# A change to a kernel

A Trainium2 kernel in Tile. Each change is traced through the code before it is run; then its result is given, and at the end why.

## The inputs

From the reference program:

~~~python
D_MODEL = 1024
BATCH = 1
SEQ = 1024
DEPTH = 2
SB_HEADS = 8
SB_HEAD_DIM = 64
SB_WIDTH = SB_HEADS * SB_HEAD_DIM
RET_HEADS = 4
RET_HEAD_DIM = 128
RET_WIDTH = RET_HEADS * RET_HEAD_DIM
EVEN_IN = 3 * SB_WIDTH + 4 * RET_WIDTH
GLA_HEADS = 4
GLA_DK = 128
GLA_DV = 256
GLA_K_WIDTH = GLA_HEADS * GLA_DK
GLA_V_WIDTH = GLA_HEADS * GLA_DV
GLA_GATE_RANK = 16
GLA_GATE_TAU = 16.0
ODD_IN = 2 * GLA_K_WIDTH + 2 * GLA_V_WIDTH + GLA_GATE_RANK
D_FF = 2816
CONV_WIDTH = 3
Q_BLOCK = 128
RET_CHUNK = 128
GLA_CHUNK = 64
ROPE_BASE = 10000.0
EPS = 1e-6
N_EVEN = (DEPTH + 1) // 2
N_ODD = DEPTH // 2
kernel_name = "hybrid_stickbreak_retention_gla_convffn"
_drawn_inputs = setup_inputs
def setup_inputs(seed: int = 0) -> dict:
    key = jax.random.key(seed)
    ks = jax.random.split(key, 20)
    f32 = jnp.float32
    def nrm(k, shape, scale):
        return jax.random.normal(k, shape, f32) * scale
    return {
        'x': nrm(ks[0], (BATCH, SEQ, D_MODEL), 1.0),
        'mix_norm_g': 1.0 + nrm(ks[1], (DEPTH, D_MODEL), 0.02),
        'even_w_in': nrm(ks[2], (N_EVEN, D_MODEL, EVEN_IN), D_MODEL ** -0.5),
        'sb_q_gain': 1.0 + nrm(ks[3], (N_EVEN, SB_HEAD_DIM), 0.02),
        'sb_k_gain': 1.0 + nrm(ks[4], (N_EVEN, SB_HEAD_DIM), 0.02),
        'ret_out_gain': 1.0 + nrm(ks[5], (N_EVEN, RET_HEAD_DIM), 0.02),
        'even_w_out': nrm(ks[6], (N_EVEN, SB_WIDTH + RET_WIDTH, D_MODEL), (SB_WIDTH + RET_WIDTH) ** -0.5),
        'odd_w_in': nrm(ks[7], (N_ODD, D_MODEL, ODD_IN), D_MODEL ** -0.5),
        'gla_w_alpha': nrm(ks[8], (N_ODD, GLA_GATE_RANK, GLA_K_WIDTH), GLA_GATE_RANK ** -0.5),
        'gla_b_alpha': nrm(ks[9], (N_ODD, GLA_K_WIDTH), 0.1),
        'gla_out_gain': 1.0 + nrm(ks[10], (N_ODD, GLA_DV), 0.02),
        'odd_w_out': nrm(ks[11], (N_ODD, GLA_V_WIDTH, D_MODEL), GLA_V_WIDTH ** -0.5),
        'ffn_norm_g': 1.0 + nrm(ks[12], (DEPTH, D_MODEL), 0.02),
        'ffn_w_up': nrm(ks[13], (DEPTH, D_MODEL, 2 * D_FF), D_MODEL ** -0.5),
        'ffn_conv_w': nrm(ks[14], (DEPTH, CONV_WIDTH, D_FF), CONV_WIDTH ** -0.5),
        'ffn_conv_b': nrm(ks[15], (DEPTH, D_FF), 0.01),
        'ffn_w_down': nrm(ks[16], (DEPTH, D_FF, D_MODEL), D_FF ** -0.5),
    }
def setup_inputs(seed=0):
    import zlib
    import numpy as np
    out = dict(_drawn_inputs(seed))
    spreads = {}
    factors = {'sb_q_gain': 8.0,
     'sb_k_gain': 8.0,
     'ret_out_gain': 4.598,
     'gla_b_alpha': 2.909,
     'gla_out_gain': 6.198,
     'ffn_norm_g': 2.784,
     'ffn_conv_b': 7.837}
    for name, (base, spread) in spreads.items():
        noise = np.random.default_rng([zlib.crc32(name.encode()), seed]).standard_normal(out[name].shape)
        drawn = base * np.exp(spread * noise) if base else spread * noise
        out[name] = __import__('jax').numpy.asarray(drawn.astype(out[name].dtype))
    for name, factor in factors.items():
        out[name] = (out[name] * factor).astype(out[name].dtype)
    return out
~~~

## The kernel

This version passes the check below. Parts that the changes do not touch are left out, as marked.

~~~python
import contextlib
import functools
import itertools
import numpy as np
import concourse.bass as bass
import concourse.tile as tile
from concourse import mybir
F32 = mybir.dt.float32
F32R = mybir.dt.float32r
BF16 = mybir.dt.bfloat16
AF = mybir.ActivationFunctionType
ALU = mybir.AluOpType
PSUM = bass.MemoryType.PSUM
P = 128
T = 1024
D = 1024
NC = 8
NF = 22
EPS = 1e-6
HALVES = (slice(0, 512), slice(512, 1024))
class Trunk:
    def __init__(self, nc, tc, a, out):
        self.nc, self.tc, self.a, self.out = nc, tc, a, out
    ORDER = (1, 2, 6, 7, 5, 4, 3)
    def op(self, p):
        return [self.big[p >= 12].tile([P, 512], F32R, tag=f"s{p}{t}", name="op", bufs=1) for t in "hl"]
    def pj(self, name, tag="pj"):
        return self.psum.tile([P, 512], F32, tag=tag, name=name, bufs=2)
    def stat(self, name, tag="st"):
        return self.psum.tile([P, 512], F32, tag=tag, name=name, bufs=1)
    def silu(self, out, x, back):
        nc, tc = self.nc, self.tc
        with tc.high_priority():
            i = nc.scalar.activation(out, x, AF.Silu)
            if back:
                with tc.issue_after(i.ins):
                    nc.scalar.preload_act_table_set("natural_log_exp_and_others")
    def load_weight(self, src, cols=D):
        parts = []
        for o in range(0, cols, 512):
            n = min(512, cols - o)
            raw = self.wp.tile([P, 512], F32, tag="wr", name="wr", bufs=6)[:, :n]
            self.nc.sync.dma_start(raw, src[:, o:o + n])
            parts.append(raw)
        return parts
    def operand(self, x, engine=None):
        nc = self.nc
        n = x.shape[1]
        hi = self.wp.tile([P, 512], F32R, tag="wh", name="wh", bufs=6)[:, :n]
        self.last_hi = nc.scalar.copy(hi, x).ins
        lo = self.wp.tile([P, 512], F32R, tag="wl", name="wl", bufs=6)[:, :n]
        self.last_lo = (engine or nc.gpsimd).tensor_tensor(lo, x, hi.bitcast(F32), op=ALU.subtract).ins
        return hi, lo
    def split_weight(self, src, cols=D):
        return [self.operand(raw) for raw in self.load_weight(src, cols)]
    def unit(self, ps, ops, half, c, m=P, last=NC - 1):
        nc = self.nc
        s = HALVES[half]
        per = NC // len(ops)
        hi, lo = ops[c // per]
        w = slice((c % per) * m, (c % per + 1) * m)
# ... lines 62 to 75 stand in the diff
        for hs in halves:
            for c in range(NC):
# ... lines 78 to 91 stand in the diff
                tb = 2 * tp + k
                o = ps[:, k * 256:(k + 1) * 256]
                t = slice(tb * P, (tb + 1) * P)
                for c in range(NC):
                    hi, lo = ws[c // 2]
                    w = slice((c % 2) * 256, (c % 2 + 1) * 256)
# ... lines 98 to 103 stand in the diff
                                     scale=self.rstd_tok[:, tb:tb + 1])
            yield
    def mean(self, name, x, hi, lo):
        nc = self.nc
        nc.scalar.copy(hi, x)
        nc.vector.tensor_tensor(lo, x, hi.bitcast(F32), op=ALU.subtract)
        ps = self.stat(name)
        nc.tensor.matmul(ps, self.ones_r, hi, start=True, stop=False)
        nc.tensor.matmul(ps, self.ones_r, lo, start=False, stop=True)
        return ps
    def rsqrt(self, out, mean, tmp, k=1.0):
        nc = self.nc
        nc.scalar.activation(out, mean, AF.Ln, scale=k, bias=self.eps)
        nc.scalar.activation(out, out, AF.Exp, scale=-0.5)
        nc.vector.scalar_tensor_tensor(tmp, mean, EPS / k, out, op0=ALU.add, op1=ALU.mult)
        nc.vector.scalar_tensor_tensor(tmp, tmp, -0.5 * k, out, op0=ALU.mult, op1=ALU.mult)
        nc.vector.scalar_tensor_tensor(out, tmp, 1.5, out, op0=ALU.add, op1=ALU.mult)
    def rms(self, pool, mean, n, eps, tag):
        nc = self.nc
        r = pool.tile([P, n], F32, tag=tag, name="rms", bufs=2)
        if isinstance(eps, float):
            nc.vector.tensor_scalar(r, mean, eps, None, op0=ALU.add)
        else:
            nc.vector.tensor_tensor(r, mean, eps.broadcast_to([P, n]), op=ALU.add)
        nc.gpsimd.tensor_tensor(r, r, self.mhalf.broadcast_to([P, n]), op=ALU.pow)
        return r
    def spread(self, ps, r):
        for j in range(r.shape[1]):
            self.nc.tensor.transpose(ps[:, j * P:(j + 1) * P], r[:, j:j + 1].broadcast_to([P, P]), self.ident)
    def norm_begin(self, pool, bufs=1, tags=("ssum0", "ssum1", "nsq")):
# ... lines 134 to 137 left out
    def square_sum(self, h, on_pool=False, add_on_pool=False, halves=(0, 1)):
        nc = self.nc
        add = (nc.gpsimd if add_on_pool else nc.vector).tensor_tensor
        for i in halves:
            s, ssum = HALVES[i], self.ssum[i]
# ... lines 143 to 146 left out
            if self.ntmp is None:
# ... lines 148 to 155 left out
            add(ssum, ssum, sq, op=ALU.add)
    def norm_chunk(self, c, h, gi, **kw):
# ... lines 158 to 160 left out
        g = self.gains[:, gi * NC + c:gi * NC + c + 1]
        hi = self.xs.tile([P, T], F32R, tag="xs", name="xhi", bufs=16)
        nc.scalar.activation(hi, h, AF.Copy, scale=g)
        lo = self.xs.tile([P, T], F32R, tag="xs", name="xlo", bufs=16)
        nc.vector.scalar_tensor_tensor(lo, h, g, hi.bitcast(F32), op0=ALU.mult, op1=ALU.subtract)
        self.xhi.append(hi)
        self.xlo.append(lo)
        self.square_sum(h, **kw)
    def norm_half(self, c, h, gi, half):
        nc = self.nc
        s = HALVES[half]
        if c not in self.xhi:
            self.xhi[c], self.xlo[c] = [self.xs.tile([P, T], F32R, tag="xs", name="x", bufs=16) for _ in range(2)]
        g = self.gains[:, gi * NC + c:gi * NC + c + 1]
        nc.scalar.activation(self.xhi[c][:, s], h[:, s], AF.Copy, scale=g)
        nc.vector.scalar_tensor_tensor(self.xlo[c][:, s], h[:, s], g, self.xhi[c][:, s].bitcast(F32),
                                       op0=ALU.mult, op1=ALU.subtract)
        self.square_sum(h, add_on_pool=True, halves=(half,))
    def norm_end(self):
        nc = self.nc
        ps = self.stat("pt")
        for tb in range(NC):
            nc.tensor.matmul(ps[:, tb:tb + 1], self.ssum[tb // 4][:, tb % 4 * P:(tb % 4 + 1) * P],
                             self.ones_d[:, 0:1], start=True, stop=True)
        self.rstd_tok = self.rms(self.cp, ps[:, :NC], NC, EPS, "rstdt")
        self.rstd = self.cp.tile([P, T], F32, tag="rstd", name="rstd", bufs=1)
        for i, (s, tag) in enumerate(zip(HALVES, ("O", "st"))):
            ps = self.stat("pn", tag)
            self.spread(ps, self.rstd_tok[:, 4 * i:4 * i + 4])
            nc.scalar.copy(self.rstd[:, s], ps)
    def out_left(self, wsrc, d, get, engine, early):
# ... lines 192 to 199 left out
        def add(o, a, b, op=ALU.subtract):
            nc.gpsimd.tensor_tensor(raw[o], raw[a], raw[b], op=op)
        def sums():
# ... lines 203 to 205 left out
            add("21", "11", "21")
            add("s2", "22", "21")
        load("11")
        if early:
            sums()
            yield
        yield operand("11")
        load("12")
        if early:
            add("11", "s2", "11", ALU.add)
            yield
        yield operand("12")
        if not early:
            sums()
        yield operand("s2")
        yield operand("21")
        if not early:
            add("11", "s2", "11", ALU.add)
        yield operand("11")
        yield operand("22")
        add("12", "12", "s2")
        yield operand("12")
    def out_lefts(self, wsrc, ds, n, engine=None, early=False):
        def get(i):
            def f(k):
                if i == 0 and k != "s2" and engine is None and not early:
# ... lines 232 to 235 left out
        ops = [self.out_left(wsrc, d, get(i), engine, early) for i, d in enumerate(ds)]
        made = [[], []]
        for _ in range(n):
            for i in range(2):
                made[i].append(next(ops[i]))
        return [itertools.chain(m, o) for m, o in zip(made, ops)]
    def out_sum(self, cat, k, c, engine):
        i, j = c, c + 4
        t1, t2 = HALVES
# ... lines 245 to 250 left out
    def out_hi(self, cat, k, c):
        i, j = c, c + 4
        b = cat[i if k in (1, 5, 7) else j][:, HALVES[k in (3, 5, 6)]]
        if k not in self.right[c]:
            self.right[c][k] = self.op(self.slot[c, k])
        return self.nc.scalar.copy(self.right[c][k][0], b).ins
    def out_lo(self, cat, k, c, engine):
        i, j = c, c + 4
        b = cat[i if k in (1, 5, 7) else j][:, HALVES[k in (3, 5, 6)]]
# ... lines 260 to 270 left out
    def out_first(self, cat, res, norm, mm, gate):
# ... lines 272 to 274 left out
        self.right = [{} for _ in range(4)]
# ... lines 276 to 287 left out
        with tc.manual_schedule(engines=self.MANUAL):
            for c in range(4):
                sm(5, c, g)
            next(norm)
            for _ in mm:
                pass
            for c in range(4):
                H(1, c)
            next(norm)
            for c in range(4):
                L(1, c, g if c == 3 else v)
            for _ in norm:
                pass
# ... lines 301 to 303 left out
            next(group)
# ... lines 305 to 323 left out
    def out_group(self, ds, ops, h, res, part, cs=range(4)):
        nc = self.nc
        t1, t2 = HALVES
        banks = {}
        begin = {}
        def product(bank, k):
            lefts = [next(o) for o in ops]
            start = (bank, 0) not in banks
            if start:
                for p in range(2):
                    banks[bank, p] = self.pj("out", {"x": "z", "y": "T", "z": "pj"}[bank])
            order = [(p, c) for c in cs for p in range(2)] if part and k == 1 else \
                [(p, c) for p in range(2) for c in cs]
            for p, c in order:
                ps = banks[bank, p]
                (hi, lo), (bh, bl) = lefts[p], self.right[c][k]
                w = slice(c * P, (c + 1) * P)
# ... lines 341 to 343 left out
        def sums(block, bank, end):
            for p, d in enumerate(ds):
                d, s = d + (4 if block[0] == "2" else 0), HALVES[block[1] == "2"]
                if (block, p) not in begin:
                    begin[block, p] = h[d][:, s] if not part else \
                        self.rr.tile([P, 512], F32, tag="rr", name="rr", bufs=8)
                    nc.sync.dma_start(begin[block, p], res[d][:, s])
                x = begin[block, p]
                i = nc.vector.tensor_tensor(h[d][:, s] if end else x, banks[bank, p], x, op=ALU.add)
                self.last_sum = i.ins
        product("x", 1)
        yield
        sums("11", "x", False)
        yield
# ... lines 358 to 362 left out
        yield
# ... lines 364 to 367 left out
        yield
        product("x", 5)
        sums("22", "x", True)
        product("z", 4)
        sums("21", "z", True)
        product("x", 3)
        sums("12", "x", True)
    def sb_qk(self, gain, pool, key):
        nc = self.nc
        ts = [self.lp.tile([P, T], F32R, tag="L", name="qk", bufs=10) for _ in range(2 + key)]
        rows = slice(0, 64), slice(64, 128)
        def evac(half, ps):
            s = HALVES[half]
# ... lines 381 to 392 stand in the diff
            for hd in range(2):
                own, other = rows[hd], rows[1 - hd]
                t = ts[hd][own, s]
                nc.scalar.copy(t, e[0][own])
                low = ts[2][own, s] if key else ts[hd][other, s]
                nc.gpsimd.tensor_tensor(low, e[0][own], t.bitcast(F32), op=ALU.subtract)
                if key:
                    nc.scalar.copy(ts[hd][other, s], t)
# ... lines 401 to 457 stand in the diff
        def evac(half, ps):
            s = HALVES[half]
            t = pool.tile([P, 512], F32, tag="e0", name="e0", bufs=2)
            u = pool.tile([P, 512], F32, tag="e1", name="e1", bufs=2)
            nc.vector.tensor_tensor(t, ps, self.cos[:, s], op=ALU.mult)
# ... lines 463 to 470 stand in the diff
        dcol = self.cols[:, 20 + h:21 + h]
        gch = float((1.0 - 2.0 ** (-5 - h)) ** 128)
        kz = self.lp.tile([P, T], F32, tag="L", name="kz", bufs=10)
        for s in HALVES:
            tp = self.psum.tile([P, 512], F32, tag="T", name="kzT", bufs=2)
            for j in range(4):
                o = s.start + j * P
                nc.tensor.transpose(tp[:, j * P:(j + 1) * P], k[:, o:o + P], self.ident)
            nc.scalar.activation(kz[:, s], tp, AF.Copy, scale=zeta)
        state = None
        for half, s in enumerate(HALVES):
            sc = self.psum.tile([P, 512], F32, tag="T", name="sc", bufs=2)
            for j in range(4):
# ... lines 484 to 486 left out
            nc.vector.scalar_tensor_tensor(
                st.rearrange("p (a b) -> p a b", b=P), sc.rearrange("p (a b) -> p a b", b=P), dcol,
                self.causal.unsqueeze(1).broadcast_to([P, 4, P]), op0=ALU.mult, op1=ALU.mult)
            ob = self.psum.tile([P, 512], F32, tag="O", name="ro", bufs=1)
            for j in range(4):
                n = half * 4 + j
                js = slice(j * P, (j + 1) * P)
                ns = slice(n * P, (n + 1) * P)
                vn = v[:, n, vc:vc + P]
                nc.tensor.matmul(ob[:, js], vn, st[:, js], start=True, stop=(n == 0))
                if n > 0:
                    nc.tensor.matmul(ob[:, js], state, q[:, ns], start=False, stop=True)
                if n < NC - 1:
                    cb = self.psum.tile([P, 512], F32, tag="z", name="cb", bufs=2)[:, :P]
# ... lines 501 to 504 left out
                    else:
                        nc.vector.scalar_tensor_tensor(new, state, gch, cb, op0=ALU.mult, op1=ALU.add)
                    state = new
            if h == 3 and half == 1:
                sq, o = [com.tile([P, 512], F32, tag="e1", name="e1", bufs=2) for _ in range(2)]
            else:
                sq, o = [pool.tile([P, 512], F32, tag=t, name=t, bufs=1) for t in ("e3", "e5")]
            nc.scalar.activation(sq, ob, AF.Square)
            nc.scalar.activation(o, ob, AF.Copy, scale=self.cols[:, 2:3])
            def norm(s=s, sq=sq, o=o):
# ... lines 515 to 517 left out
                yield
                r = self.rms(pool, ps[:, :4], 4, self.epsxi[:, h:h + 1], "r4")
                yield
# ... lines 521 to 527 left out
            if half == 0:
                for _ in norm():
                    pass
        return norm()
    def gate(self, src, cat, res, pool, norm):
        nc = self.nc
        ps = [self.pj("pj") for _ in range(2)]
        ops = self.split_weight(src)
        self.lefts = self.out_lefts(self.a["wo_e"], (0, 1), 2)
        def mms():
            for c in (0, *range(NC - 1, 0, -1)):
                for half in range(2):
                    self.unit(ps[half], ops, half, c, last=1)
                yield
        mm = mms()
        for _ in range(3):
            next(mm)
        u = [None, None]
        def evac(half, step):
            s = HALVES[half]
            if step == 0:
                t = pool.tile([P, 512], F32, tag="e0", name="e0", bufs=2)
                nc.vector.tensor_tensor(t, ps[half], self.rstd[:, s], op=ALU.mult)
                u[half] = t
                i = nc.scalar.activation(t, t, AF.Silu)
                if half == 1:
                    with self.tc.issue_after(i.ins):
                        nc.scalar.preload_act_table_set("natural_log_exp_and_others")
                return i.ins
            else:
                return nc.vector.tensor_tensor(cat[7][:, s], cat[7][:, s], u[half], op=ALU.mult).ins
        return self.out_first(cat, res, norm, mm, evac)
    def mixer_constants(self, pool, even=True):
# ... lines 561 to 564 left out
        self.ones8 = pool.tile([P, 1], F32, name="ones8")
        self.zeros = pool.tile([P, 1], F32, name="zeros")
        self.ident_bf = pool.tile([P, P], BF16, name="ident_bf")
        self.mneg = pool.tile([P, P], BF16, name="mneg")
        neg = self.wp.tile([P, 512], F32, tag="wr", name="neg", bufs=6)[:, :P]
        nc.sync.dma_start(neg, a["con"][:, 2 * P:])
        nc.vector.tensor_copy(self.ident_bf, self.ident)
        nc.vector.tensor_copy(self.mneg, neg)
        nc.vector.memset(self.bd, 0.0)
        nc.vector.memset(self.bd[0:64, 0:1], 1.0 / 64)
        nc.vector.memset(self.bd[64:128, 1:2], 1.0 / 64)
        nc.vector.memset(self.ones8, 1.0 / 128)
        nc.vector.memset(self.zeros, 0.0)
# ... lines 578 to 614 stand in the diff
                nc.sync.dma_start(self.sin, a["rope"][1])
# ... lines 616 to 646 stand in the diff
        return cat, group
    def gla_block(self, d, half, h):
        c, g = d % 4, self.gains[:, 2 * NC + d:2 * NC + d + 1]
        s = HALVES[half]
        if (d >= 4, half) != (False, 1):
            k = {(False, 0): 1, (True, 0): 2, (True, 1): 3}[d >= 4, half]
            self.direct(c, k, h[:, s], g)
        if (d >= 4, half) == (False, 1):
            self.late.append((h, half))
        else:
            self.square_sum(h, add_on_pool=(d >= 4) != (half == 1), halves=(half,))
    def direct(self, c, k, x, g):
        nc = self.nc
        hi, lo = self.right[c][k] = self.op(self.slot[c, k])
        nc.scalar.activation(hi, x, AF.Copy, scale=g)
        nc.vector.scalar_tensor_tensor(lo, x, g, hi.bitcast(F32), op0=ALU.mult, op1=ALU.subtract)
    def gla_split(self, k, c, x, engine):
        nc = self.nc
        hi, lo = self.right[c][k] = self.op(self.slot[c, k])
        i = nc.scalar.copy(hi, x)
        engine.tensor_tensor(lo, x, hi.bitcast(F32), op=ALU.subtract)
        return i.ins
    def gla_mixed(self, cs, h, keep=()):
        nc = self.nc
        t1, t2 = HALVES
        t = {}
        for i, c in enumerate(cs):
            ga, gb = [self.gains[:, 2 * NC + d:2 * NC + d + 1] for d in (c, c + 4)]
# ... lines 675 to 680 left out
        yield
# ... lines 682 to 688 left out
        for c in cs:
            z, w = t[c][2], h[c + 4][:, t1]
            gb = self.gains[:, 2 * NC + c + 4:2 * NC + c + 5]
            nc.vector.scalar_tensor_tensor(w, w, gb, z, op0=ALU.mult, op1=ALU.subtract)
            self.gla_split(4, c, w, nc.vector)
    def pair_raw(self, u, v):
        raw = {}
        for k, src, s in (("11", u, 0), ("21", v, 0), ("22", v, 1), ("12", u, 1)):
            raw[k] = self.load_weight(src[:, s * 512:(s + 1) * 512], 512)[0]
        return raw
    def project_pair(self, u, v, fin, pool, s2, ahead=False):
        nc = self.nc
        ops = self.up_operands(self.pair_raw(u, v), s2)
        if ahead:
            ops = iter(list(ops))
        banks = {}
        def product(bank, k):
            hi, lo = next(ops)
            start = bank not in banks
            if start:
                banks[bank] = self.psum.tile([P, 512], F32, tag="T" if bank == "z" else "pj", name="pp", bufs=2)
            ps = banks[bank]
            for c in range(4):
                bh, bl = self.right[c][k]
                w = slice(c * P, (c + 1) * P)
# ... lines 714 to 717 left out
        def add(x, y):
            nc.vector.tensor_tensor(y, x, y, op=ALU.add)
            return y
        p, p2, p7 = [pool.tile([P, 512], F32, tag=t, name=t, bufs=1) for t in ("p", "p2", "p7")]
        nc.scalar.copy(p, product("x", 1))
        yield
        fin("11", add(product("y", 2), p))
        yield
        nc.scalar.copy(p2, product("x", 6))
        yield
        nc.scalar.copy(p7, product("z", 7))
        yield
        fin("22", add(product("x", 5), p7))
        yield
        fin("21", add(product("z", 4), p2))
        yield
        fin("12", product("x", 3))
        yield
    def value_operands(self, hp, s):
        a = self.a
        cs = slice(s * 512, (s + 1) * 512)
        u, v = a["wod_v"][2 * hp], a["wod_v"][2 * hp + 1]
        raw = {}
        for k, src in (("11", u[0]), ("21", v[0]), ("22", v[1]), ("12", u[1])):
            raw[k] = self.load_weight(src[:, cs], 512)[0]
        return self.up_operands(raw, self.wp.tile([P, 512], F32, tag="wr", name="ws", bufs=6))
    def gla_values(self, s, ops, vt):
        nc = self.nc
        banks = {}
        def product(bank, k):
            hi, lo = next(ops)
            start = bank not in banks
            if start:
                tag = {"x": "pj", "y": "z", "z": "T"}[bank]
                banks[bank] = [self.psum.tile([P, 512], F32, tag=tag, name="pv", bufs=2) for _ in range(2)]
            for i in range(4):
                ps = banks[bank][i // 2][:, (i % 2) * 256:(i % 2 + 1) * 256]
                t = slice(i * P, (i + 1) * P)
                for j in range(2):
                    bh, bl = self.right[2 * s + j][k]
                    w = slice(j * 256, (j + 1) * 256)
# ... lines 759 to 762 left out
        def out(bank, t, cols, first=False):
            for i in range(4):
# ... lines 765 to 767 left out
                if first and s == 0:
                    nc.scalar.copy(o, ps)
                else:
                    nc.vector.tensor_tensor(o, ps, o, op=ALU.add)
        product("x", 1)
        out("x", 0, 0, True)
        yield
        product("y", 2)
        out("y", 0, 0)
        yield
        product("x", 6)
        out("x", 0, 1, True)
        yield
        product("z", 7)
        out("z", 1, 1, True)
        yield
        product("x", 5)
        out("x", 1, 1)
        yield
        product("z", 4)
        out("z", 0, 1)
        yield
        product("x", 3)
        out("x", 1, 0, True)
    def gla_decay(self, h, ga, pool, fac):
        nc = self.nc
        bias = self.cols[:, 8 + h:9 + h]
        eq, ek = [self.ap.tile([P, T], F32, tag="ac", name=n, bufs=8) for n in ("eq", "ek")]
        for s in HALVES:
            ps = self.stat("al", ("st", "O")[s.start > 0])
            nc.tensor.matmul(ps, self.walpha[:, h * P:(h + 1) * P], ga[:, s], start=True, stop=True)
            l, sp = eq[:, s], ek[:, s]
            nc.scalar.activation(l, ps, AF.Abs, bias=bias)
            nc.vector.tensor_scalar(sp, ps, bias, 0.0, op0=ALU.add, op1=ALU.min)
            nc.scalar.activation(l, l, AF.Exp, scale=-1.0)
            nc.scalar.activation(l, l, AF.Ln, bias=1.0)
            nc.vector.tensor_tensor(sp, l, sp, op=ALU.subtract)
            nc.vector.tensor_tensor_scan(sp, self.reset, sp, 0.0, op0=ALU.mult, op1=ALU.add)
        sp3 = ek.rearrange("p (a b) -> p a b", b=P)
        nc.vector.tensor_tensor(fac[:, :7], sp3[:, :7, 127], sp3[:, :7, 63], op=ALU.subtract)
        nc.vector.tensor_tensor(fac[:, :7], fac[:, :7], sp3[:, 1:, 63], op=ALU.add)
        nc.scalar.activation(fac[:, :7], fac[:, :7], AF.Exp, scale=-1.0 / 16)
        mid = pool.tile([P, NC], F32, tag="mid", name="mid", bufs=2)
        nc.vector.tensor_copy(mid, sp3[:, :, 63])
        nc.vector.tensor_tensor(sp3, sp3, mid.unsqueeze(2).broadcast_to([P, NC, P]), op=ALU.subtract)
        nc.scalar.activation(eq, ek, AF.Exp, scale=-1.0 / 16)
        nc.scalar.activation(ek, ek, AF.Exp, scale=1.0 / 16)
        nc.vector.tensor_tensor(eq, eq, self.rstd, op=ALU.mult)
        nc.gpsimd.tensor_tensor(ek, ek, self.rstd2, op=ALU.mult)
        return eq, ek
    def gla_qk(self, h, eq, ek, pool, s2):
        nc = self.nc
        def fin(block, x):
            s = HALVES[block in ("12", "22")]
            if block[0] == "1":
                nc.vector.scalar_tensor_tensor(eq[:, s], x, float(128.0 ** -0.5), eq[:, s], op0=ALU.mult, op1=ALU.mult)
            else:
                nc.vector.tensor_tensor(ek[:, s], x, ek[:, s], op=ALU.mult)
        for _ in self.project_pair(self.a["wod_t"][h], self.a["wod_t"][4 + h], fin, pool, s2):
            pass
    def gla_gates(self, h, o, pool, s2, later=None):
        nc = self.nc
        def fin(block, x):
            s = HALVES[block in ("12", "22")]
            c = o[block[0] == "2"]
            t = pool.tile([P, 512], F32, tag="p", name="p", bufs=1) if block == "12" else x
            nc.vector.tensor_tensor(t, x, self.rstd[:, s], op=ALU.mult)
# ... lines 835 to 844 left out
    def gla_attend(self, h, q, k, v, fac, pool):
# ... lines 846 to 848 left out
        cat = [self.ap.tile([P, T], F32, tag="ac", name="go", bufs=8) for _ in range(2)]
        for s in HALVES:
            tp = self.psum.tile([P, 512], F32, tag="z", name="gkT", bufs=2)
# ... lines 852 to 856 left out
        for half, s in enumerate(HALVES):
            sc = self.psum.tile([P, 512], F32, tag="T", name="gsc", bufs=2)
# ... lines 859 to 865 left out
            ob = [self.psum.tile([P, 512], F32, tag="z", name="go", bufs=2) for _ in range(2)]
            for j in range(4):
                n = half * 4 + j
                js = slice(j * P, (j + 1) * P)
# ... lines 870 to 877 left out
                    cb = self.psum.tile([P, 512], F32, tag="O", name="gcb", bufs=1)[:, :256]
# ... lines 879 to 902 left out
    def odd_mixer(self, start, dec, outs, res):
        nc, tc, a = self.nc, self.tc, self.a
        def pool(name, side="left"):
            return tc.alloc_tile_pool(name=name, bufs=1, side=side, reuse_waits="tile")
        h, first, mixed, keep = start
# ... lines 908 to 922 left out
        for _ in mixed:
            pass
        for _ in self.gla_values(0, first, v[0]):
            pass
        t2_hi = self.t2_hi
        for i, (x, half) in enumerate(self.late):
# ... lines 929 to 938 left out
        for _ in self.gla_mixed((2, 3), h):
# ... lines 940 to 950 left out
        nc.vector.tensor_tensor(self.rstd2, self.rstd, self.rstd, op=ALU.mult)
        decay_input()
        work = self.gla_values(1, ops, v[0])
# ... lines 954 to 974 left out
        for h in range(4):
# ... lines 976 to 980 left out
            if h == 2:
                v.append(self.vp.tile([P, NC, 512], F32, tag="v", name="gv", bufs=1))
# ... lines 983 to 996 left out
        cat = []
# ... lines 998 to 1003 left out
        old, self.slot = self.right, dict(zip([(c, k) for k in (1, 2, 3, 6, 7, 5, 4) for c in range(4)], free))
# ... lines 1005 to 1012 left out
        def end():
# ... lines 1014 to 1116 left out
    def ffn_mixed(self, cs, h, gi, tmp):
# ... lines 1118 to 1139 left out
        for c in cs:
# ... lines 1141 to 1143 left out
            last = split(c, 4, z, v)
# ... lines 1145 to 1165 left out
    def ffn_up(self, layer, j, pools, gout, stores, first=None, mid=None, stats=None):
# ... lines 1167 to 1222 left out
    GROUPS = (3, 3, 3, 2)
# ... lines 1224 to 1226 left out
    def load_a(self, g, k, m):
# ... lines 1228 to 1230 left out
        src = self.a["wdn"][self.dlayer, j + (k in ("12", "22"))]
# ... lines 1232 to 1237 left out
    def load_b(self, g, k, m):
# ... lines 1239 to 1241 left out
        src = self.gsp[j + (k in ("21", "22"))]
# ... lines 1243 to 1296 left out
    def ffn_down(self, h, after, before_last):
        nc = self.nc
        steps = [(g, k) for g in range(len(self.GROUPS)) for k in self.ORDER]
# ... lines 1300 to 1303 left out
        def multiply(g, k, m, n):
            start, end = m == 0 and k in (1, 2, 7), m == self.GROUPS[g] - 1
# ... lines 1306 to 1343 left out
    def layer(self, cat, group, wout, res, gi, layer, after, final, gsp):
        nc, tc = self.nc, self.tc
        def pool(name, side="left", space=None):
            kw = {} if space is None else {"space": space}
            return tc.alloc_tile_pool(name=name, bufs=1, side=side, reuse_waits="tile", **kw)
# ... lines 1349 to 1367 left out
        begin = self.last_sum
        for _ in self.out_group((2, 3), self.out_lefts(wout, (2, 3), 0, nc.vector), h, res, False):
# ... lines 1370 to 1403 left out
        first = [ops, mid, lambda: self.norm_end()]
# ... lines 1405 to 1473 left out
        first = itertools.chain([next(ops) for _ in range(3)], ops)
# ... lines 1475 to 1480 left out
    def run(self):
        nc, tc, a = self.nc, self.tc, self.a
        with tc.tile_pool(name="cp", bufs=1) as self.cp, \
# ... lines 1484 to 1486 left out
            self.psum = tc.alloc_tile_pool(name="psm", bufs=1, space=PSUM)
# ... lines 1488 to 1492 left out
            wpre = [self.split_weight(a["we_t"][0])]
# ... lines 1494 to 1544 left out
def _constants():
# ... lines 1546 to 1554 left out
    rope = np.stack([np.concatenate([cos, cos]), np.concatenate([sin, -sin])]).astype(np.float32)
# ... lines 1556 to 1562 left out
def _layout(i):
    f = {k: np.asarray(v) for k, v in i.items()}
    con, rope, zeta, dcol, epsxi = _constants()
# ... lines 1566 to 1608 left out
~~~

## The check

Each version is built for the chip and then run in the instruction-level simulator with its race detector on. The run must end, and the outputs must be finite and agree with the reference within bounds. A version can fail by a data race, a semaphore race, a deadlock, NaN or inf, wrong values, a read of memory that it has not written, or a refusal by the build. The simulator fills memory that was never written with NaN and refuses most reads of bytes that still belong to an earlier tile. Tile gives a tile its slot at its first write; tiles of one tag take their slots in the order in which the code first writes them, while other ready work may be reordered; a deadlock over slots is found when the kernel is built.

## Change 1, to the kernel above

~~~diff
--- before.py
+++ after.py
@@ -62,14 +62,49 @@
         nc.tensor.matmul(ps[:m], hi[:, w], self.xhi[c][:, s], start=(c == 0), stop=False)
         nc.tensor.matmul(ps[:m], hi[:, w], self.xlo[c][:, s], start=False, stop=False)
         nc.tensor.matmul(ps[:m], lo[:, w], self.xhi[c][:, s], start=False, stop=(c == last))
+    def begin(self, gen):
+        if gen is not None:
+            wait = next(gen, None)
+            if wait is not None:
+                self.pending.append([wait, gen])
+    def tick(self):
+        for x in list(self.pending):
+            x[0] -= 1
+            if x[0] <= 0:
+                x[0] = next(x[1], None)
+                if x[0] is None:
+                    self.pending.remove(x)
+    def flush(self):
+        while self.pending:
+            self.tick()
+    def work(self, gens):
+        gens = list(gens)
+        next(gens[0])
+        for g, ahead in zip(gens, gens[1:] + [None]):
+            for i, _ in enumerate(g):
+                if i == 6 and ahead is not None:
+                    next(ahead)
+                self.tick()
+                yield True
+    def weave(self, attend, work, total):
+        acc = done = 0
+        for w in attend:
+            acc += w
+            while done < acc / total and next(work[0], None):
+                done += 1 / work[1]
+        for _ in work[0]:
+            pass
     def project(self, src, evac, tag="pj"):
         ops = self.split_weight(src)
+        yield
         for half in range(2):
             ps = self.pj("pj", tag)
             for c in range(NC):
                 self.unit(ps, ops, half, c)
-            evac(half, ps)
-    def project_chunks(self, units, w=None, pre=None, halves=((0, 1),)):
+                if c == NC - 1:
+                    self.begin(evac(half, ps))
+                yield
+    def project_chunks(self, units, w=None, halves=((0, 1),)):
         ops = w or [self.split_weight(src) for src, _, _ in units]
         pss = [[self.psum.tile([P, 512], F32, tag=t, name="pj", bufs=2 if t in ("pj", "z", "T") else 1)
                 for t in (tags if isinstance(tags, tuple) else (tags, tags))] for _, _, tags in units]
@@ -78,14 +113,14 @@
                 for op, ps in zip(ops, pss):
                     for half in hs:
                         self.unit(ps[half], op, half, c)
-        if pre is not None:
-            pre()
         for half in range(2):
             for (_, evac, _), ps in zip(units, pss):
-                evac(half, ps[half])
+                self.begin(evac(half, ps[half]))
+            self.flush()
     def project_tok(self, srcs, vt, tags=()):
         nc = self.nc
         ws = [op for s in srcs for op in self.split_weight(s)]
+        yield
         for tp in range(4):
             ps = self.pj("pv", tags[tp] if tp < len(tags) else "pj")
             for k in range(2):
@@ -98,6 +133,8 @@
                     nc.tensor.matmul(o, self.xhi[c][:, t], hi[:, w], start=(c == 0), stop=False)
                     nc.tensor.matmul(o, self.xhi[c][:, t], lo[:, w], start=False, stop=False)
                     nc.tensor.matmul(o, self.xlo[c][:, t], hi[:, w], start=False, stop=(c == NC - 1))
+                    if c % 2 and (c < NC - 1 or k == 0):
+                        yield
             for k in range(2):
                 tb = 2 * tp + k
                 nc.scalar.activation(vt[:, tb, :], ps[:, k * 256:(k + 1) * 256], AF.Copy,
@@ -381,12 +418,14 @@
             e = [pool.tile([P, 512], F32, tag=t, name=t, bufs=2) for t in ("e0", "e1")]
             nc.vector.tensor_tensor(e[0], ps, self.rstd[:, s], op=ALU.mult)
             nc.scalar.activation(e[1], e[0], AF.Square)
+            yield 2
             st = self.stat("st")
             for j in range(4):
                 nc.tensor.matmul(st[:, 2 * j:2 * j + 2], e[1][:, j * P:(j + 1) * P], self.bd, start=True, stop=True)
             r = self.rms(pool, st[:, :8], 8, EPS, "r8")
+            nc.scalar.copy(e[1].rearrange("p (a b) -> p a b", b=64), r.unsqueeze(2).broadcast_to([P, 8, 64]))
+            yield 6
             st = self.stat("sp")
-            nc.gpsimd.tensor_copy(e[1].rearrange("p (a b) -> p a b", b=64), r.unsqueeze(2).broadcast_to([P, 8, 64]))
             for j in range(4):
                 nc.tensor.transpose(st[:, j * P:(j + 1) * P], e[1][:, j * P:(j + 1) * P], self.ident)
             nc.vector.scalar_tensor_tensor(e[0], e[0], gain, st, op0=ALU.mult, op1=ALU.mult)
@@ -401,57 +440,61 @@
         return evac, ts
     def sb_attend(self, q, k, v, vc, cat, pool):
         nc = self.nc
-        ob = None
+        old, ob = [None, None], [None]
+        def front(qb, hd, b, e, end):
+            qs = slice(qb * P, (qb + 1) * P)
+            n = e - b
+            rows = slice(64 * hd, 64 * hd + 64)
+            z = self.psum.tile([P, 512], F32, tag="z", name="z", bufs=2)[:, :n]
+            nc.tensor.matmul(z, q[hd][:, qs], k[hd][:, b:e], start=True, stop=False)
+            nc.tensor.matmul(z, q[hd][rows, qs], k[2][rows, b:e], start=False, stop=(e != end))
+            if e == end:
+                nc.tensor.matmul(z[:, n - P:], self.ident_bf, self.mneg, start=False, stop=True)
+            r = pool.tile([P, 513], F32, tag="r", name="r", bufs=3)
+            rest = r[:, :n]
+            w = pool.tile([P, 512], F32, tag="w", name="w", bufs=3)[:, :n]
+            nc.scalar.activation(rest, z, AF.Sigmoid, scale=-1.0)
+            nc.scalar.activation(w, z, AF.Sigmoid)
+            if e == end:
+                first = 1.0
+            else:
+                first = r[:, n:n + 1]
+                nc.gpsimd.tensor_copy(first, old[hd][:, 0:1])
+            nc.vector.tensor_tensor_scan(rest[:, ::-1], rest[:, ::-1], self.zeros[:, :n], first,
+                                         op0=ALU.mult, op1=ALU.add)
+            old[hd] = r
+            m = n - (e == end)
+            nc.vector.tensor_tensor(w[:, :m], w[:, :m], r[:, 1:m + 1], op=ALU.mult)
+            return w
+        def back(w, qb, hd, b, e, end):
+            n = e - b
+            if qb % 4 == 0 and hd == 0:
+                ob[0] = self.psum.tile([P, 512], F32, tag="O", name="O", bufs=1)
+            tp = self.psum.tile([P, 512], F32, tag="T", name="T", bufs=2)
+            for j in range(n // P):
+                js = slice(j * P, (j + 1) * P)
+                nc.tensor.transpose(tp[:, js], w[:, js], self.ident)
+            wt = pool.tile([P, 512], F32, tag="wt", name="wt", bufs=2)
+            (nc.vector.tensor_copy if hd else nc.scalar.copy)(wt[:, :n], tp[:, :n])
+            for j in range(n // P):
+                nc.tensor.matmul(ob[0][64 * hd:64 * hd + 64, (qb % 4) * P:(qb % 4 + 1) * P],
+                                 v[:, b // P + j, vc + 64 * hd:vc + 64 * hd + 64], wt[:, j * P:(j + 1) * P],
+                                 start=(e == end and j == 0), stop=(b == 0 and j == n // P - 1))
+            if qb % 4 == 3 and b == 0 and hd == 1:
+                nc.vector.tensor_copy(cat[:, qb * P - 384:qb * P + P], ob[0])
+        steps = []
         for qb in range(NC):
-            qs = slice(qb * P, (qb + 1) * P)
-            if qb % 4 == 0:
-                ob = self.psum.tile([P, 512], F32, tag="O", name="O", bufs=1)
             end = (qb + 1) * P
-            old = [None, None]
-            e = end
-            while e > 0:
-                b = max(0, e - 512)
-                n = e - b
-                wts = []
-                for hd in range(2):
-                    rows = slice(64 * hd, 64 * hd + 64)
-                    z = self.psum.tile([P, 512], F32, tag="z", name="z", bufs=2)[:, :n]
-                    nc.tensor.matmul(z, q[hd][:, qs], k[hd][:, b:e], start=True, stop=False)
-                    nc.tensor.matmul(z, q[hd][rows, qs], k[2][rows, b:e], start=False, stop=(e != end))
-                    if e == end:
-                        nc.tensor.matmul(z[:, n - P:], self.ident_bf, self.mneg, start=False, stop=True)
-                    r = pool.tile([P, 513], F32, tag="r", name="r", bufs=3)
-                    rest = r[:, :n]
-                    l = pool.tile([P, 512], F32, tag="l", name="l", bufs=3)[:, :n]
-                    nc.scalar.activation(rest, z, AF.Sigmoid, scale=-1.0)
-                    nc.scalar.activation(l, z, AF.Sigmoid)
-                    if e == end:
-                        first = 1.0
-                    else:
-                        first = r[:, n:n + 1]
-                        nc.gpsimd.tensor_copy(first, old[hd][:, 0:1])
-                    nc.vector.tensor_tensor_scan(rest[:, ::-1], rest[:, ::-1], self.zeros[:, :n], first,
-                                                 op0=ALU.mult, op1=ALU.add)
-                    old[hd] = r
-                    m = n - (e == end)
-                    nc.vector.tensor_tensor(l[:, :m], l[:, :m], r[:, 1:m + 1], op=ALU.mult)
-                    tp = self.psum.tile([P, 512], F32, tag="T", name="T", bufs=2)
-                    for j in range(n // P):
-                        js = slice(j * P, (j + 1) * P)
-                        nc.tensor.transpose(tp[:, js], l[:, js], self.ident)
-                    wt = pool.tile([P, 512], F32, tag="wt", name="wt", bufs=2)
-                    (nc.vector.tensor_copy if hd else nc.scalar.copy)(wt[:, :n], tp[:, :n])
-                    wts.append(wt)
-                for j in range(n // P):
-                    kb = b // P + j
-                    for hd in range(2):
-                        nc.tensor.matmul(ob[64 * hd:64 * hd + 64, (qb % 4) * P:(qb % 4 + 1) * P],
-                                         v[:, kb, vc + 64 * hd:vc + 64 * hd + 64],
-                                         wts[hd][:, j * P:(j + 1) * P],
-                                         start=(e == end and j == 0), stop=(b == 0 and j == n // P - 1))
-                e = b
-            if qb % 4 == 3:
-                nc.vector.tensor_copy(cat[:, qb * P - 384:qb * P + P], ob)
+            for e in range(end, 0, -512):
+                steps += [(qb, hd, max(0, e - 512), e, end) for hd in range(2)]
+        last = None
+        for x in steps:
+            w = front(*x)
+            if last is not None:
+                back(*last)
+            last = (w, *x)
+            yield x[3] - x[2]
+        back(*last)
     def ret_rope(self, src, pool):
         nc = self.nc
         rot = self.lp.tile([P, T], F32, tag="L", name="rot", bufs=10)
@@ -463,8 +506,7 @@
             nc.vector.tensor_tensor(u[0:64], ps[64:128], self.sin[64:128, s], op=ALU.mult)
             nc.vector.tensor_tensor(u[64:128], ps[0:64], self.sin[0:64, s], op=ALU.mult)
             nc.gpsimd.tensor_tensor(rot[:, s], t, u, op=ALU.add)
-        self.project(src, evac)
-        return rot
+        return rot, self.project(src, evac)
     def ret_attend(self, h, q, k, v, vc, cat, pool, com):
         nc = self.nc
         zeta = self.cols[:, 16 + h:17 + h]
@@ -578,37 +620,36 @@
         self.zeros = self.zeros.broadcast_to([P, 512])
     def even_mixer(self, wpre, res):
         nc, tc, a = self.nc, self.tc, self.a
+        self.pending = []
         cat = [self.ap.tile([P, T], F32, tag="ac", name="cat", bufs=8) for _ in range(NC)]
         def values(com, u, tags=()):
             v = com.tile([P, NC, 256], F32, tag="v", name="v", bufs=2)
-            for _ in self.project_tok([a["we_v"][u, 0], a["we_v"][u, 1]], v, tags):
-                pass
-            return v
+            return v, self.project_tok([a["we_v"][u, 0], a["we_v"][u, 1]], v, tags)
         with tc.tile_pool(name="lp", bufs=1, reuse_waits="tile") as self.lp, \
                 tc.tile_pool(name="com", bufs=1, reuse_waits="tile") as com:
             self.mixer_constants(com)
             with tc.tile_pool(name="sb", bufs=1, reuse_waits="tile") as pool:
-                def qk(p, w=None):
+                def qk(p):
                     (eq, q), (ek, k) = [self.sb_qk(self.cols[:, i:i + 1], com, i) for i in range(2)]
-                    if w is not None:
-                        self.project_chunks([(None, eq, "pj"), (None, ek, "z")], w)
-                    else:
-                        self.project(a["we_t"][p], eq)
-                        self.project(a["we_t"][4 + p], ek)
-                    return q, k
+                    if p == 0:
+                        self.project_chunks([(None, eq, "pj"), (None, ek, "z")], wpre)
+                        return q, k, []
+                    return q, k, [self.project(a["we_t"][p], eq), self.project(a["we_t"][4 + p], ek)]
                 def raw_gate(h):
                     def evac(half, ps):
-                        s = HALVES[half]
-                        nc.vector.tensor_tensor(cat[4 + h][:, s], ps, self.rstd[:, s], op=ALU.mult)
-                    self.project(a["we_t"][16 + h], evac)
-                    for s in HALVES:
+                        c = cat[4 + h][:, HALVES[half]]
+                        nc.vector.tensor_tensor(c, ps, self.rstd[:, HALVES[half]], op=ALU.mult)
                         t = com.tile([P, 512], F32, tag="e1", name="sg", bufs=2)
-                        nc.scalar.activation(t, cat[4 + h][:, s], AF.Sigmoid)
-                        nc.gpsimd.tensor_tensor(cat[4 + h][:, s], cat[4 + h][:, s], t, op=ALU.mult)
+                        nc.scalar.activation(t, c, AF.Sigmoid)
+                        nc.gpsimd.tensor_tensor(c, c, t, op=ALU.mult)
+                    return self.project(a["we_t"][16 + h], evac)
                 def rope(i):
                     return self.ret_rope(a["we_t"][8 + i], com)
-                q, k = qk(0, wpre)
-                v = [values(com, 0, ("T", "T"))]
+                q, k, _ = qk(0)
+                v, work = values(com, 0, ("T", "T"))
+                for _ in self.work([work]):
+                    pass
+                v = [v]
                 self.cos = cat[7]
                 self.sin = com.tile([P, T], F32, tag="sin", name="sin")
                 nc.sync.dma_start(self.cos, a["rope"][0])
@@ -616,31 +657,46 @@
                 nc.vector.tensor_tensor(self.cos, self.cos, self.rstd, op=ALU.mult)
                 nc.vector.tensor_tensor(self.sin, self.sin, self.rstd, op=ALU.mult)
                 for p in range(4):
-                    self.sb_attend(q, k, v[p // 2], (p % 2) * P, cat[p], pool)
+                    self.flush()
+                    attend = self.sb_attend(q, k, v[p // 2], (p % 2) * P, cat[p], pool)
+                    gens = []
                     if p < 3:
-                        q, k = qk(p + 1)
+                        q, k, gens = qk(p + 1)
                     if p % 2 == 0:
-                        v.append(values(com, 1 + p // 2))
+                        x, g = values(com, 1 + p // 2)
+                        v.append(x)
+                        gens.append(g)
                     else:
-                        for h in ((0, 1) if p == 1 else (2,)):
-                            raw_gate(h)
+                        gens += [raw_gate(h) for h in ((0, 1) if p == 1 else (2,))]
+                    if p == 3:
+                        q, g = rope(0)
+                        k, g2 = rope(4)
+                        gens += [g, g2]
+                    self.weave(attend, (self.work(gens), 64 if p < 3 else 48), 72 * P)
                 v = v[2]
-                q, k = rope(0), rope(4)
             with tc.tile_pool(name="ret", bufs=1, reuse_waits="tile") as pool:
                 self.epsxi = pool.tile([P, 4], F32, tag="epsxi", name="epsxi")
                 nc.sync.dma_start(self.epsxi, a["epsxi"])
+                def run(*gens):
+                    for _ in self.work(gens):
+                        pass
                 for h in range(4):
                     if h == 2:
-                        v = values(com, 3)
+                        v, g = values(com, 3)
+                        run(g)
                     elif h == 1:
-                        qn = rope(h + 1)
+                        qn, g = rope(h + 1)
+                        run(g)
                     norm = self.ret_attend(h, q, k, v, (h % 2) * P, cat[4 + h], pool, com)
                     if h % 2 == 0:
-                        qn = rope(h + 1)
+                        qn, g = rope(h + 1)
+                        run(g)
                         list(norm)
-                        k = rope(5 + h)
+                        k, g = rope(5 + h)
+                        run(g)
                     elif h < 3:
-                        k = rope(5 + h)
+                        k, g = rope(5 + h)
+                        run(g)
                         list(norm)
                     q = qn
                 group = self.gate(a["we_t"][19], cat, res, com, norm)
~~~

### Trace

1. The diff in order.
   - `begin/tick/flush/work/weave`: new generator scheduler, state `self.pending`; no memory.
   - `project`: becomes a generator; `project_tok`, already one, gets more yields; weight tags `wr/wh/wl` (6 each), PSUM `pj`.
   - `project_chunks`: `pre` removed; evacuations go through `begin` and `flush`.
   - `sb_qk.evac`: yields 2 and 6; the `e[1]` broadcast moves from GpSimd to ScalarE; PSUM tag `st` (1).
   - `sb_attend`: split into `front`/`back` with one step of lag; tags `z` 2, `T` 2, `O` 1, `r` 3, `w` 3, `wt` 2.
   - `ret_rope`, `raw_gate`, `values`, `qk`: return generators.
   - `even_mixer`: weaves attention with projections; tags `L` 10, `v` 2, `e0/e1` 2.

2. Do the generators run to the end with the right counts? `project` yields once after the weights, then 2×8 = 16. `project_tok` yields once, then per `tp` 4 at `k=0` (c = 1,3,5,7), 3 at `k=1` and one at the end, so 32. Work for p=0 is 16+16+32 = 64, for p=1 16+16+16+16 = 64, for p=2 64, for p=3 48. These equal the constants `64 if p < 3 else 48`. The attention yields n = 128(qb+1) in total for each of two heads, 36·128·2 = 72·P. `for _ in work[0]` finishes any remainder.

3. Can the pending evacuations overlap so that `e0/e1/st` run out? `begin` happens at the 8th unit, and the tick in that same iteration takes 2 to 1. The next tick runs stage two and stores 6, and six ticks later stage three runs, at unit 15. The next `begin` is at unit 16, so one evacuation is live in the weave. In `project_chunks` two begin per half and `flush` drains both, using two `e0` and two `e1`. Each `st` bank is written and read inside one stage. The last `ek` evacuation is carried by ticks of the next generator, and `self.flush()` at the top of each p covers the rest.

4. Is the moved copy legal? `nc.scalar.copy(e[1]..., r.unsqueeze(2).broadcast_to(...))` reads SBUF and writes SBUF on ScalarE. The Trainium skill's SBUF page allows both. `r` is written by the GpSimd pow in `rms` just before, and tracked. The bd matmuls read `e[1]` before it is overwritten; same tile, so that order is tracked too.

5. Do weight slots suffice? `next(ahead)` at `i == 6` splits the next weights while the current ones are in use. Worst case: `ek` holds 2 and `values` takes 4, which is 6 of 6. With two projects it is 4. In p=0 and p=2 the 4-piece `values` is last, so nothing comes on top. Closed.

6. Operands for the woven attention: `attend` receives `q, k` before `q, k, gens = qk(p + 1)` rebinds them, and the generator keeps its own. `L` holds 5 + 5 = 10 while pair p is read and p+1 written; pair p+2 takes slots of p after that attention ends. In p=3 there are 5 and two rotations. `v`: v[0] and v[1] fill two slots; v[2] is written in p=2, after v[0]'s last reader in p=1. `raw_gate` writes cat[4], [5], [6]; `cos` is cat[7], untouched.

7. `r` and `w` in `front`: for qb=4 the steps are (hd0, 128..640), (hd1, 128..640), (hd0, 0..128), (hd1, 0..128). The third `r` copies column 0 of `old[0]`; the fourth needs the slot of the first, whose readers are then done. With 3 slots this closes. `w` has at most the new one and `last`, 2 of 3. `tp` and `wt` live within one `back`.

8. The accumulator bank `O`: previously `if qb % 4 == 0:` stood outside the chunk loop, so one `ob` per four query blocks. Now `back` has `if qb % 4 == 0 and hd == 0: ob[0] = self.psum.tile(... tag="O" ..., bufs=1)`. How often is that met?
   - qb=0: one chunk, e=128, b=0. hd0 allocates once; hd1 uses it. Then qb=1..3 add to it and the copy at qb=3, b=0, hd=1 reads it.
   - qb=4: end=640, chunks (128,640) and (0,128). `back` for hd0, e=640 allocates tile A; four matmuls, the first with `start=True`, none with stop, as b=128. hd1 does the same in rows 64..127.
   - `back` for hd0, e=128: `qb % 4 == 0 and hd == 0` holds again, so a tile B replaces A. Its matmul has `start=(e == end and j == 0)`, and 128 ≠ 640, so start is False and stop is True.

9. What does that matmul add to? B's first write is an accumulating one; B itself never received a starting matmul at columns 0:128. The half sum from keys 128..639 was made in A, and nothing reads A. With `bufs=1`, B gets the bank that A used, once A's last matmul is done. The Trainium skill's PSUM page states that a matmul without `first_mm` adds where the written bit is set and overwrites where it is clear. The bits are still set by A, so the physical sum on the chip could even be complete. Yet the bytes added to belong to A, an earlier tile, and B's accumulation has to read them.

10. Could something make the two tiles one? No printed line does: the name is rebound, `tile()` gives a new tile, and its first access is the start=False matmul. The check refuses most reads of bytes that still belong to an earlier tile, and an accumulate is such a read. Under that rule the run stops at qb=4, second chunk, hd0, on every schedule. qb=5..7 have qb % 4 ≠ 0 and start their own columns correctly in B.

11. Remaining places: the `run(*gens)` calls in the retention part drive one generator each to the end, with `next(gens[0])` consuming the weight yield. `rope` and `raw_gate` evacuations return None, which `begin` accepts. Callers of `project_chunks` with `pre` in left-out lines cannot be seen.

12. Weighing: scheduling, slots and operands close. The surviving fault is the second allocation of `O` at qb=4, certain on every schedule. The forecast is a refused read, in the accumulate, of bytes left by the earlier tile. The doubt is that the simulator might let the accumulate continue by written bits in the same bank, in which case the values would come out right.

Verdict before the run: it reads memory that it has not written, or goes out of bounds (chance of passing: 20 in 100).

### Result

The version read memory that it had not written, or went out of bounds.

~~~text
RuntimeError: Attempt to read data for psum tensor O_1113 (id: 53) accessed memory that's potentially conflicting with
  - O_1010 (line 472, 
~~~

## Trying a fix

Steps 8 to 10 found this fault. O_1113 (id: 53) fits tile B and O_1010 tile A; the message is cut after "line 472, ". The repair must keep one `O` tile through both chunks of qb=4, so its allocation also needs `e == end`.

~~~diff
--- before.py
+++ after.py
@@ -469,5 +469,5 @@
         def back(w, qb, hd, b, e, end):
             n = e - b
-            if qb % 4 == 0 and hd == 0:
+            if qb % 4 == 0 and hd == 0 and e == end:
                 ob[0] = self.psum.tile([P, 512], F32, tag="O", name="O", bufs=1)
             tp = self.psum.tile([P, 512], F32, tag="T", name="T", bufs=2)
~~~

At qb=4 only the chunk ending at 640 now allocates `O`; the chunk ending at 128 adds to that same tile, and qb=5 to 7 follow in it. That gives two `O` tiles per attention, and the copy at qb=3 frees the first before the second is written. No space is added. The remaining risk is a fault in the woven evacuations that this error hid; steps 3 and 6 count those as closing. Chance of passing: 88 in 100.

The patched version passed the check.

The pass confirms that `and e == end` closes the fault and that no second one stood behind it in the simulator; the patched version was not run on a chip. The patch cures: both chunks of a head at qb=4 now sum in one tile. It gives up no part of the change and no overlap between attention and projections. The woven projections and evacuations passed only together with it, so no run tested them alone.

## Why change 1 failed

The rule that decides comes from the check: most reads of bytes that still belong to an earlier tile are refused, and an accumulating matmul reads what it adds to. Before the change, `if qb % 4 == 0:` stood outside `while e > 0:`, so the chunk loop could not repeat the allocation.

With `bufs=1` both tiles share one bank. The Trainium skill's PSUM page says that written bits persist and that a matmul without `first_mm` adds where they are set, so on a chip the sum would likely come out complete (not run). That would rest on the shared bank alone: in any other bank the sum from keys 128 to 639 would be missing. With the patch the code asks for one tile and no longer depends on it.

The trace in hindsight. Steps 8 to 10 decided it, and they hold. Recounts hold: work 64, 64, 64 and 48; attention 72·P; `L` 5 + 5 = 10; weights 2 + 4 = 6. The result settles step 12's doubt whether the simulator might let the accumulate continue by written bits: it refuses. The pass of the patched version bears out the closures of steps 2 to 7 for the simulator only. Step 11 left callers of `project_chunks` with `pre` open because their lines are left out; the pass shows that none broke that run.

To carry over. When a loop nest is flattened into steps, check that an accumulator allocated once per outer trip is not allocated again for an inner chunk whose matmul has a false start flag; run a trip with two chunks, here qb=4.
